# A change to a kernel

A Trainium2 kernel in raw Bass. Each change is traced through the code before it is run; then its result is given, and at the end why.

## The inputs

From the reference program:

~~~python
D_MODEL = 1024
BATCH = 1
SEQ = 512
DEPTH = 1
GRID_W = 64
CTX_LEN = 256
GLA_HEADS = 4
GLA_DK = 64
GLA_DV = 128
GLA_WIDTH = GLA_HEADS * GLA_DV
GATE_RANK = 16
GATE_NORMALIZER = 16.0
CHUNK = 64
POOL_WINDOWS = (2, 4, 8, 16)
POOL_GROUP = 128
POOL_WIDTH = POOL_GROUP * len(POOL_WINDOWS)
MIX_WIDTH = GLA_WIDTH + POOL_WIDTH
Q_COLS = GLA_HEADS * GLA_DK
K_COLS = GLA_HEADS * GLA_DK
V_COLS = GLA_WIDTH
G_COLS = GLA_WIDTH
A_COLS = 2 * GATE_RANK
P_COLS = POOL_WIDTH
OFF_K = Q_COLS
OFF_V = OFF_K + K_COLS
OFF_G = OFF_V + V_COLS
OFF_A = OFF_G + G_COLS
OFF_P = OFF_A + A_COLS
IN_COLS = OFF_P + P_COLS
N_GROUPS = 4
EXPERTS_PER_GROUP = 8
N_EXPERTS = N_GROUPS * EXPERTS_PER_GROUP
TOP_K_INNER = 2
D_EXPERT = 256
EPS = 1e-6
DEPTH_2 = 2
N_A_LAYERS = DEPTH_2 // 2
N_B_LAYERS = DEPTH_2 - N_A_LAYERS
GDN_HEADS = 8
GDN_DK = 128
GDN_DV = 128
GDN_KDIM = GDN_HEADS * GDN_DK
GDN_VDIM = GDN_HEADS * GDN_DV
QKV_DIM = 2 * GDN_KDIM + GDN_VDIM
CONV_WIDTH = 4
SB_HEADS = 8
def setup_inputs(seed=0):
    out = dict(first_inputs(seed))
    for name, value in second_inputs(seed + 1).items():
        if name != "x":
            out[name + "_2"] = value
    return out
def setup_inputs(seed=0):
    import zlib
    import numpy as np
    out = dict(_drawn_inputs(seed))
    spreads = {}
    factors = {'attn_norm_2': 5.377,
     'ffn_norm_2': 5.193,
     'gdn_o_gain_2': 8.0,
     'kv_norm_2': 23.134,
     'k_gain_2': 22.888,
     'sb_q_gain_2': 26.708}
    for name, (base, spread) in spreads.items():
        noise = np.random.default_rng([zlib.crc32(name.encode()), seed]).standard_normal(out[name].shape)
        drawn = base * np.exp(spread * noise) if base else spread * noise
        out[name] = __import__('jax').numpy.asarray(drawn.astype(out[name].dtype))
    for name, factor in factors.items():
        out[name] = (out[name] * factor).astype(out[name].dtype)
    return out
~~~

## The kernel

This version passes the check below. Parts that the changes do not touch are left out, as marked.

~~~python
from contextlib import ExitStack
import numpy as np
import concourse.bass as bass
from concourse import mybir
F32 = mybir.dt.float32
U8 = mybir.dt.uint8
F32R = mybir.dt.float32r
ALU = mybir.AluOpType
ACT = mybir.ActivationFunctionType
AX = mybir.AxisListType
P = 128
D = 1024
KT = D // P
T = 512
# ... lines 15 to 18 left out
SLOTS = 8
NEXP = 32
FF = 2816
FT = FF // P
HEADS = 8
# ... lines 24 to 26 left out
LEVELS = 6
# ... lines 28 to 37 left out
        self.at, n = {}, 0
# ... lines 39 to 88 left out
    blocks, at = [], {}
# ... lines 90 to 103 left out
def program(nc, xT, ctxT, stream, experts, small, params, heads8, wdec, table, windows, outT):
    with ExitStack() as ctx:
# ... lines 106 to 110 left out
        def over(name, shape, dt, below, skip=0):
            return nc.alloc_sbuf_tensor_at(name, shape, dt, offset=home[below] + skip)
# ... lines 113 to 141 left out
        block_in = [kept_sem(f"block_in{s}") for s in range(SLOTS)]
# ... lines 143 to 199 left out
        def norm(name, src, dst, gain, shift=None, n=T, also=None, loads=None):
            with ExitStack() as st:
                sq = sb(name + "_sq", [P, KT, n], on=st)
                rs = sb(name + "_rs", [P, n], on=st)
                squared, summed, root, scaled = (sem(name + s) for s in ("_squared", "_summed", "_root", "_scaled"))
# ... lines 205 to 249 left out
        mix = sb("mix", [P, KT, T], on=mixed)
# ... lines 251 to 281 left out
        cs_zero, cs_ready, squared, summed, root, row_kept, mod_turned, mod_ready, gready = (
# ... lines 283 to 288 left out
        wd_zero, wd_in, wa_rounded, wa_split, w_rounded, w_split = (
# ... lines 290 to 296 left out
        with nc.Block() as block:
# ... lines 298 to 459 left out
            def _(act):
# ... lines 461 to 490 left out
                def keep(out, bank, scale=1.0, width=T, rows=slice(0, P)):
                    act.activation(out, ps[rows, bank, 0:width], ACT.Copy, scale=scale).then_inc(kept_act, 1)
# ... lines 493 to 683 left out
        with nc.Block() as block:
# ... lines 685 to 689 left out
            def _(pe):
# ... lines 691 to 731 left out
                def outputs(t):
                    bank = OUT_BANK[t]
                    pe.wait_ge(sc_kept, 2 * t + 2)
                    for n in range(2):
# ... lines 736 to 739 left out
                        for d in range(2):
                            for cc in range(2):
                                for h in (2 * n, 2 * n + 1):
# ... lines 743 to 745 left out
                                    pe.matmul(ps[:, bank + h % 2, o:o + 64],
                                              SS[r, 2 * d + h // 2, 4 + c if d == 0 else 11 - c, :],
                                              qb[r, 2 * d + h // 2, c * 64:(c + 1) * 64], start=False, stop=False,
                                              skip_group_check=True)
# ... lines 750 to 824 left out
            def _(act):
# ... lines 826 to 837 left out
                def root(n):
# ... lines 839 to 863 left out
            def _(ve):
# ... lines 865 to 884 left out
                def gate(t):
                    ve.wait_ge(o_sq, t + 1)
                    ve.scalar_tensor_tensor(oT[:, :, tile_of(t)], oT[:, :, tile_of(t)], col("gla"), gs[:, :, tile_of(t)],
                                            ALU.mult, ALU.mult).then_inc(o_gated, 1)
# ... lines 889 to 923 left out
        def fast_project_out(name, act_in, first_block, gate, next_block, meanwhile=None, places=None):
            with ExitStack() as st:
# ... lines 926 to 930 left out
                a_rounded, a_split, w_rounded, used, added = (
# ... lines 932 to 1020 left out
        one = sb("one", [P, 8, TT, 1], on=moe)
# ... lines 1022 to 1064 left out
        sg = sb("sg", [P, 2, 256], on=moe)
# ... lines 1066 to 1085 left out
        with nc.Block() as block:
# ... lines 1087 to 1167 left out
            def _(pe):
# ... lines 1169 to 1212 left out
                for b in range(TT):
                    m = pe.matmul(ps[:, 5, (b + 1) * NEXP:(TT + 1) * NEXP], ones,
                                  chosen[:, b:b + 1, :].to_broadcast([P, TT - b, NEXP]), start=False, stop=False,
                                  skip_group_check=True)
# ... lines 1217 to 1314 left out
            def _(act):
# ... lines 1316 to 1369 left out
                for x in (ab_hi, ab_lo):
                    act.activation(x[:, :, 8:32], tab[:, 0:KT * 24].rearrange("p (k n) -> p k n", k=KT), ACT.Copy,
                                   scale=0.0).then_inc(ab_rounded, 1)
# ... lines 1373 to 1434 left out
            def _(ve):
# ... lines 1436 to 1513 left out
                key, place, base, less, over_, more, upto_, beyond_by = (ex_[:, n, :] for n in range(8))
# ... lines 1515 to 1628 left out
        Z = sb("Z", [P, HEADS, T], on=gdn)
# ... lines 1630 to 1640 left out
        rs = sb("g_rs", [P, 2, 2, T], on=st)
# ... lines 1642 to 1644 left out
        relay, h_rounded, h_split, w_rounded, w_split = (
            sem(n) for n in ("g_relay", "g_h_rounded", "g_h_split", "g_w_rounded", "g_w_split"))
        merged, x_ready, squared_x, mean_sum, rooted_x, inverted_x, inv_out, fin_kept, scaled_x = (
# ... lines 1648 to 1651 left out
        def part(x, t, h):
# ... lines 1653 to 1657 left out
        with nc.Block() as block:
# ... lines 1659 to 1787 left out
            def _(act):
# ... lines 1789 to 1806 left out
                def round_x(t):
                    act.wait_ge(scaled_x, 8 * t + 8)
                    act.activation(inv_fin[:, t * P:(t + 1) * P], ps[:, 6 + t % 2, P:2 * P], ACT.Copy
                                   ).then_inc(fin_kept, 1)
                    for h in range(2):
                        act.activation(part(g_hi, t, h), part(hn, t, h), ACT.Copy).then_inc(h_rounded, 1)
# ... lines 1813 to 1874 left out
            def _(ve):
# ... lines 1876 to 1936 left out
                def one_turn(t, before, final):
                    def convolve(u, j):
                        ve.wait_ge(blocks_done, t * 8 + BG + place_of(u, j) + 1)
                        x, raw = head((Q, K, V)[j], t, u), ps[:, 4 * u + j, :]
                        for w in range(3, -1, -1):
                            tap = par[:, bass.ds((t * 2 + u) * 4 + PARAMS.at["conv"][0] + 32 * j + w, 1)]
                            late = 3 - w
# ... lines 1944 to 1996 left out
        with nc.Block() as block:
# ... lines 1998 to 2015 left out
            def _(pe):
# ... lines 2017 to 2054 left out
                def level(p, lv):
                    last = lv == LEVELS
# ... lines 2057 to 2067 left out
                    for u in range(2):
                        tT = tT2[:, p % 2, u, :]
                        pe.wait_ge(S["m_copy"][u], COPIES * p + (COPIES if last else 2 * lv))
# ... lines 2071 to 2102 left out
            def _(act):
                def exp_rows(p, u):
# ... lines 2105 to 2108 left out
                    act.activation(er[:, u, :], dm[:, u, :], ACT.Exp).then_inc(S["exprow"][u], 1)
                def exps(p, u):
                    act.wait_ge(S["diff"][u], 2 * p + 2)
                    act.activation(dm[:, u, :], dm[:, u, :], ACT.Exp).then_inc(S["expd"][u], 1)
# ... lines 2113 to 2132 left out
                def keep_result(p, u):
                    h = 2 * p + u
                    act.wait_ge(S["fin_done"][u], p + 1)
                    for n, keep in enumerate((V, K)):
                        act.activation(keep[:, h, :], ps[:, 4 * u + 2 + n, :], ACT.Copy).then_inc(S["fin_kept"][u], 1)
# ... lines 2138 to 2140 left out
                act.activation(flat(last_rs), flat(last_rs), ACT.Ln).then_inc(last_logs, 1)
                act.wait_ge(last_logs, 1)
                act.activation(flat(last_rs), flat(last_rs), ACT.Exp, scale=-0.5).then_inc(last_inverse, 1)
# ... lines 2144 to 2187 left out
            def _(ve):
# ... lines 2189 to 2247 left out
                for part in (difference, decays, read_products, first_level):
                    for u in range(2):
                        part(0, u)
# ... lines 2251 to 2298 left out
        eps_set, n_sum, n_root, n_inv, a_done, w_rounded, used, added = (
            sem(f"on_{n}") for n in ("eps_set", "sum", "root", "inv", "a_done", "w_rounded", "used", "added"))
        n_back, z_scaled, x_ready, x_rounded, x_split = (
            [sem(f"on_{n}{g}") for g in range(2)] for n in ("back", "z_scaled", "x_ready", "x_rounded", "x_split"))
# ... lines 2303 to 2308 left out
        t_places = (over("t_hhi", [P, KT, T], F32R, "St"), over("t_hlo", [P, KT, T], F32R, "Z"),
                    over("t_act", [P, FT, T], F32, "mix"), over("t_sq", [P, KT, T], F32, "hn"),
# ... lines 2311 to 2319 left out
        HT = T // 2
        x_first = (over("s_xhi", [P, 4, 4, HT], F32R, "St"), over("s_xlo", [P, 4, 4, HT], F32R, "Z"))
        x_more = over("s_xmore", [P, 4, 4, HT], F32R, "tab",
                      -(-(home["tab"] + 4 * TABLES["level"].start - 128) // 256) * 256 + 128 - home["tab"])
        x_last = over("s_xlast", [P, 2, 4, HT], F32R, "St", 18432)
        s_w = (over("s_wfirst", [P, 4, 2, 512], F32R, "hn"), over("s_wlast", [P, 3, 2, 512], F32R, "KD"))
        x_raw = (over("s_xraw", [P, 4, 4, HT], F32, "Z"), over("s_xlraw", [P, 2, 4, HT], F32, "St", 18432),
                 over("s_xmraw", [P, 4, 4, HT], F32, "tab",
# ... lines 2328 to 2353 stand in the diff
                return s_w[0][:, o, rest, :] if o < 4 else s_w[1][:, o - 4, rest, :]
            def x_hi(o):
                return x_first[0][:, o, :, :] if o < 4 else x_more[:, o - 4, :, :]
            def x_lo(o):
                return x_first[1][:, o, :, :] if o < 4 else x_last[:, o - 4, :, :] if o < 6 else x_more[:, 3, :, :]
            def x_of(o):
                return x_raw[0][:, o, :, :] if o < 4 else x_raw[1][:, o - 4, :, :] if o < 6 else x_raw[2][:, 3, :, :]
            def raw_w(o):
                return s_raw[0][:, o, 1, :] if o < 4 else s_raw[1][:, o - 4, 1, :]
            def out_of(p, o):
                return ps[:, 4 - 4 * (p % 2) + BANKS[o], 0:HT]
            def block(n, which, i):
                b = B0 + 2 * n + which
                return b % SLOTS, at(16 * (b // SLOTS + 1), i, 4)
            def weights(n, which, half):
                return ring[:, (B0 + 2 * n + which) % SLOTS, half * 512:(half + 1) * 512]
            def tensor(pe):
# ... lines 2371 to 2407 stand in the diff
                    pe.wait_ge(a_split, f + 1)
                    for n in PLACES:
                        if f == 0:
                            pe.wait_ge(act_ready, 4 + (FT - 1 if n >= 4 else FT))
                        c = slice(n * P, (n + 1) * P)
                        m = three(pe, ps[:, n, :], d_w[:, f % 2, 0, c], d_w[:, f % 2, 1, c],
                                  a_hi[:, f % 2, :], a_lo[:, f % 2, :], f == 0, f == FT - 1)
                        if f == FT - 1:
                            m.then_inc(last_row, 1)
                    if f < FT - 1:
                        m.then_inc(row_done, 1)
            def round_down(act, f):
# ... lines 2420 to 2426 stand in the diff
            def rest_of_down(ve, f):
                ve.wait_ge(w_rounded, 7 * FT + f + 1)
                ve.tensor_tensor(d_w[:, f % 2, 1, :], ring[:, (B1 + f) % SLOTS, :], d_w[:, f % 2, 0, :].bitcast(F32),
                                 ALU.subtract).then_inc(blocks_done, 1)
            def round_row(act, f):
# ... lines 2432 to 2438 stand in the diff
                ve.wait_ge(act_ready, 4 + f + 1)
                ve.tensor_tensor(act_[:, f, :], act_[:, f, :], rs[:, :], ALU.mult).then_inc(u_scaled, 1)
            def rest_of_row(ve, f):
                ve.wait_ge(a_rounded, f + 1)
# ... lines 2443 to 2449 stand in the diff
                act.activation(raw_of(k), res[:, k, :].rearrange("p (h t) -> p h t", h=2), ACT.Copy, scale=gain
                               ).then_inc(x_ready, 1)
                if k < 4:
                    act.activation(x_hi(0)[:, k, :], res[:, k, 0:HT], ACT.Copy, scale=gain).then_inc(x_rounded, 1)
            def square_tile(act, k):
# ... lines 2455 to 2524 stand in the diff
                    if f + 1 < FT and f + 1 >= 2:
                        round_down(act, f + 1)
            def gpsimd(pool):
                pool.wait_ge(squared, 1)
                for k in range(1, KT):
                    pool.wait_ge(squared, k + 1)
                    if k > 1:
                        pool.wait_ge(added_up, k - 1)
                    pool.tensor_tensor(sg[:, 0, :], sg[:, 0, :], sg[:, 1 + (k - 1) % 3, :], ALU.add
                                       ).then_inc(added_up, 1)
            def form_x(ve, out, one, two, part):
                ve.tensor_tensor(x_of(out)[:, part, :], x_of(one)[:, part, :], x_of(two)[:, part, :], ALU.subtract).then_inc(x_formed, 1)
            def rest_of_x(ve, o, rounded, part=slice(0, 4)):
                ve.wait_ge(x_rounded, rounded)
# ... lines 2539 to 2569 stand in the diff
                    m.then_inc(blocks_done, 2)
# ... lines 2571 to 2684 stand in the diff
                        rest_of_row(ve, f)
                        if f + 1 < FT:
                            scale_row(ve, f + 1)
                    if f + 1 < FT and f + 1 >= 2:
                        rest_of_down(ve, f + 1)
                for n, place in enumerate(PLACES):
                    ve.wait_ge(last_row, n + 1)
                    ve.tensor_tensor(res[:, place, :], ps[:, place, :], res[:, place, :], ALU.add
                                     ).then_inc(added, 1)
                    if beside is not None and n:
# ... lines 2695 to 2697 left out
        def last_heads(row_done, last_row, came):
            (copied, squared, summed, mean_read, rooted, inverted, normed, v_kept, h_rounded, h_split, w_rounded,
             used) = (sem(f"sb_{n}") for n in ("copied", "squared", "summed", "mean_read", "rooted", "inverted",
                                               "normed", "v_kept", "h_rounded", "h_split", "w_rounded", "used"))
# ... lines 2702 to 2704 left out
            kv_hi = over("t_kvhi", [P, KT, T], F32R, "mix")
# ... lines 2706 to 2719 left out
            def tensor(pe):
# ... lines 2721 to 2726 left out
                for n in range(TILES):
# ... lines 2728 to 2735 left out
                    x_hi, x_lo = (h_hi, h_lo) if n < HEADS else (kv_hi, kv_lo)
                    for i, k in enumerate(PLACES if n == 0 else range(KT)):
# ... lines 2738 to 2740 left out
                        m = three(pe, bank(n), w_hi[:, n % 2, c], w_lo[:, n % 2, c],
                                  x_hi[:, k, :], x_lo[:, k, :], i == 0, i == KT - 1)
# ... lines 2743 to 2756 left out
            def gpsimd(pool):
                pool.wait_ge(blocks_done, B2)
                for n in range(2):
                    pool.wait_ge(w_rounded, n + 1)
# ... lines 2761 to 2768 left out
            def round_block(act, n):
                s = (B2 + n) % SLOTS
                act.wait_ge(block_in[s], 16 * ((B2 + n) // SLOTS + 1))
                if n == 0:
                    act.wait_ge(row_done, FT - 1)
                if n == 1:
                    act.wait_ge(last_row, KT)
                act.activation(w_hi[:, n % 2, :], ring[:, s, :], ACT.Copy).then_inc(w_rounded, 1)
            def round_tile(act, n):
                k = PLACES[n]
                act.wait_ge(came, n + 1)
                act.activation(h_hi[:, k, :], res[:, k, :], ACT.Copy, scale=col("attn", KT + k)).then_inc(h_rounded, 1)
            def scalar(act):
                def round_kv(part):
# ... lines 2783 to 2785 left out
                def root(n):
                    act.wait_ge(mean_read, n + 1)
                    act.activation(roots[n % 8], roots[n % 8], ACT.Sqrt).then_inc(rooted, 1)
# ... lines 2789 to 2794 left out
                for n in range(BLOCKS):
# ... lines 2796 to 2808 left out
                    if n == 5:
                        act.wait_ge(x_column, 2)
                        act.activation(x_inv[:, :, 0], x_inv[:, :, 0], ACT.Sqrt).then_inc(x_rooted, 1)
# ... lines 2812 to 2814 left out
                for n in range(0, 8, 2):
                    act.activation(mix[:, n, :], ps[:, n, :], ACT.Copy, scale=x_inv[:, n // 2, :]).then_inc(v_kept, 1)
# ... lines 2817 to 2821 left out
            def vector(ve):
# ... lines 2823 to 2839 left out
                def rest_of_block(n):
                    ve.wait_ge(w_rounded, n + 1)
                    ve.tensor_tensor(w_lo[:, n % 2, :], ring[:, (B2 + n) % SLOTS, :], w_hi[:, n % 2, :].bitcast(F32),
                                     ALU.subtract).then_inc(blocks_done, 1)
                def normalise(n):
                    dst, gain = (Q, col("qgain")) if n < HEADS else (K, col("kgain"))
                    ve.wait_ge(rooted, n + 1)
                    ve.reciprocal(roots[n % 8], roots[n % 8]).then_inc(inverted, 1)
# ... lines 2848 to 2852 left out
                for n in range(BLOCKS):
# ... lines 2854 to 2860 left out
                    if n == 6:
                        ve.wait_ge(x_rooted, 1)
                        ve.reciprocal(x_inv[:, :, 0], x_inv[:, :, 0]).then_inc(x_rooted, 1)
# ... lines 2864 to 2874 left out
                for n in range(1, 8, 2):
                    ve.tensor_scalar(mix[:, n, :], ps[:, n, :], x_inv[:, n // 2, :], None, ALU.mult).then_inc(v_kept, 1)
# ... lines 2877 to 2880 left out
        with nc.Block() as block:
# ... lines 2882 to 2885 left out
            def _(pe):
# ... lines 2887 to 2935 left out
                for n in range(KT):
                    pe.wait_ge(blocks_done, BGO + n + 1)
                    for k in range(KT):
                        c = slice(k * P, (k + 1) * P)
                        if n == 0:
                            pe.wait_ge(x_split[k // 4], TT)
# ... lines 2942 to 2947 left out
            def _(ve):
# ... lines 2949 to 2963 left out
                def invert(n):
                    rows = slice(32 * n, 32 * n + 8)
                    ve.wait_ge(n_root, n + 1)
                    ve.reciprocal(nrm[rows, :], nrm[rows, :]).then_inc(n_inv, 1)
                def scale_z(n, g):
                    ve.wait_ge(n_back[g], n + 1)
                    if n:
                        ve.wait_ge(x_ready[g], n)
                    ve.scalar_tensor_tensor(tz[:, hs(g), :], Z[:, hs(g), chunk(n)], col("ogain"),
                                            four_heads(ps[:, 6 + g, :]), ALU.mult, ALU.mult).then_inc(z_scaled[g], 1)
                def rest_of_block(n):
                    ve.wait_ge(w_rounded, n + 1)
# ... lines 2976 to 2991 left out
                last = TT - 1
                rest_of_block(0)
                invert(last)
                for g in range(2):
                    scale_z(last, g)
                    ve.wait_ge(z_scaled[g], last + 1)
                    ve.wait_ge(o_kept2[g], last + 1)
                    ve.tensor_tensor(Q[:, hs(g), chunk(last)], Q[:, hs(g), chunk(last)], tz[:, hs(g), :], ALU.mult
                                     ).then_inc(x_ready[g], 1)
                for g in range(2):
                    ve.wait_ge(x_rounded[g], last + 1)
# ... lines 3003 to 3028 left out
            def _(act):
# ... lines 3030 to 3035 left out
                def round_x(n):
                    for g in range(2):
                        act.wait_ge(x_ready[g], n + 1)
                        act.activation(a_hi[:, hs(g), chunk(n)], Q[:, hs(g), chunk(n)], ACT.Copy
                                       ).then_inc(x_rounded[g], 1)
# ... lines 3041 to 3083 left out
        with nc.Block() as block:
            @block.tensor
            def _(pe):
                def scores(h):
# ... lines 3088 to 3090 left out
                    for a in range(TT):
                        own = slice(a * P, (a + 1) * P)
                        pe.matmul(z[:, own], K[:, h, own], Q[:, h, own], start=a == 0, stop=False,
                                  skip_group_check=True)
                        if a < TT - 1:
                            at, wide = SIDE[a]
                            pe.matmul(z[:, at:at + wide], K[:, h, own], Q[:, h, T - wide:T], start=a < 2, stop=False,
                                      skip_group_check=True)
# ... lines 3099 to 3120 left out
                def values(h):
# ... lines 3122 to 3125 left out
                    for a in range(TT):
                        own = slice(a * P, (a + 1) * P)
                        m = pe.matmul(out[:, own], V[:, a, h, :], att[:, h % 2, own], start=a == 0, stop=False,
                                      skip_group_check=True)
# ... lines 3130 to 3143 left out
            def _(act):
# ... lines 3145 to 3155 left out
                def weights(h):
                    act.wait_ge(rest_done, h + 1)
                    if h >= 2:
                        act.wait_ge(o_done, h - 1)
                    act.activation(att[:, h % 2, :], packed_ps(h), ACT.Exp).then_inc(att_done, 1)
                def keep(h):
                    act.wait_ge(o_done, h + 1)
                    act.activation(Q[:, h, :], ps[:, 6 + h % 2, :], ACT.Copy).then_inc(o_kept, 1)
# ... lines 3164 to 3194 left out
        a_rounded, a_split, w_rounded, used, added, stored = (
# ... lines 3196 to 3309 left out
~~~

## The check

Each version is built for the chip and then run in the instruction-level simulator with its race detector on. The run must end, and the outputs must be finite and agree with the reference within bounds. A version can fail by a data race, a semaphore race, a deadlock, NaN or inf, wrong values, a read of memory that it has not written, or a refusal by the build. The simulator fills memory that was never written with NaN and refuses most reads of bytes that still belong to an earlier tile.

## Change 1, to the kernel above

~~~diff
--- before.py
+++ after.py
@@ -2328,26 +2328,28 @@
                       -(-(home["tab"] + 4 * TABLES["level"].start - 128) // 256) * 256 + 128 - home["tab"]))
         s_raw = (over("s_wfraw", [P, 4, 2, 512], F32, "hn"), over("s_wlraw", [P, 3, 2, 512], F32, "KD"))
         d_w = over("d_w", [P, 2, 2, 1024], F32R, "hn")
-        s_v = over("s_v", [P, 3, HT], F32, "mix", 4 * FT * T)
         def feed_forward(layer, came_used, came):
             act_, rs, a_hi, a_lo = (t_places[n] for n in (2, 4, 5, 6))
             sg = hctx[:, :, :].rearrange("p (a b) t -> p a (b t)", b=2)
             B0 = STREAM[f"gu{layer}"].start
             B1 = STREAM[f"down{layer}"].start
             names = ("x_ready", "x_formed", "x_rounded", "x_split", "squared", "added_up", "summed", "root",
-                     "formed", "w_rounded", "w_split", "product", "p_copied", "v_made", "u_made", "g_made",
+                     "formed", "w_rounded", "w_split", "product", "moved", "u_made",
                      "g_scaled", "silu", "u_scaled", "act_ready", "a_rounded", "a_split", "row_done", "last_row",
                      "added")
             (x_ready, x_formed, x_rounded, x_split, squared, added_up, summed, root,
-             formed, w_rounded, w_split, product, p_copied, v_made, u_made, g_made,
+             formed, w_rounded, w_split, product, moved, u_made,
              g_scaled, silu_done, u_scaled, act_ready, a_rounded, a_split, row_done, last_row,
              added) = (sem(f"ff_{n}{layer}") for n in names)
             TURN = 4
             turns = (FT - 2) // TURN
-            A11, A21S, S2, S3, A12, S4, A22 = range(7)
-            BANKS = (0, 1, 2, 3, 0, 1, 3)
-            X_SPLIT = (1, 4, 5, 6, 7, 8, 9)
-            p1, q_sum, w_sum = (s_v[:, n, :] for n in range(3))
+            A11, S2, S3, S1, A12, S4, A22 = range(7)
+            B11, T2, T3, T1, B21, B22, T4 = range(7)
+            BANKS = (0, 1, 3, 2, 0, 2, 3)
+            ROUNDED = (1, 4, 2, 3, 5, 6, 7)
+            def done(p, o):
+                return max(7 * p, 1) if o == 0 else 7 * p + 7 + (p < FT - 1) if o == 6 else 7 * p + 1 + o
+            X_SPLIT = (1, 4, 6, 7, 8, 9, 10)
             def at(count, i, each):
                 return count if i is None else i * (TURN * each) + count
             def w_of(o, rest):
@@ -2371,37 +2373,42 @@
                 def times(p, o, i=None):
                     if o == 0:
                         pe.wait_ge(act_ready, at(p + 3, i, 1))
-                    if o in (0, 1):
-                        pe.wait_ge(w_split, at(6 * p + o + 1, i, 6))
-                    if o == 2:
+                        pe.wait_ge(w_split, at(6 * p + 1, i, 6))
+                    if o == 1:
                         pe.wait_ge(w_split, at(6 * p + 5, i, 6))
-                    if o == 4:
-                        pe.wait_ge(p_copied, at(p + 1, i, 1))
+                        pe.wait_ge(moved, at(2 * p + 1, i, 2))
+                    if o == 3:
+                        pe.wait_ge(moved, at(2 * p + 2, i, 2))
                     if o == 5:
                         pe.wait_ge(w_split, at(6 * p + 6, i, 6))
-                        pe.wait_ge(v_made, at(2 * p + 2, i, 2))
+                        pe.wait_ge(u_made, at(2 * p + 1, i, 2))
                     if o == 6:
                         pe.wait_ge(blocks_done, at(B0 + 2 * p + 2, i, 2))
-                        pe.wait_ge(u_made, at(2 * p + 1, i, 2))
                     for k in range(4):
                         c = slice(k * P, (k + 1) * P)
                         for last, w, x in ((0, 0, x_hi(o)), (0, 1, x_hi(o)), (1, 0, x_lo(o))):
-                            m = pe.matmul(out_of(p, o), w_of(o, w)[:, c], x[:, k, :], start=k == 0 and o < 4 and w < 1
-                                          and not last, stop=k == 3 and last == 1, skip_group_check=o >= 4)
+                            m = pe.matmul(out_of(p, o), w_of(o, w)[:, c], x[:, k, :], start=k == 0 and o in (0, 2) and w < 1
+                                          and not last, stop=k == 3 and last == 1, skip_group_check=o not in (0, 2))
                     m.then_inc(product, 1)
-                for o in range(7):
+                def one_pair(p, i=None):
+                    for o in range(1, 6):
+                        times(p, o, i)
+                    times(p + 1, 0, i)
+                    times(p, 6, i)
+                for o in range(6):
                     pe.wait_ge(x_split, X_SPLIT[o])
                     times(0, o)
-                    if o == 1:
+                    if o == 4:
                         pe.wait_ge(added_up, KT - 1)
                         pe.matmul(ps[:, 3, :], ones, sg[:, 0, :], start=True, stop=True).then_inc(summed, 1)
+                times(1, 0)
+                pe.wait_ge(x_split, X_SPLIT[6])
+                times(0, 6)
+                pe.wait_ge(root, 1)
                 with pe.Fori(0, turns) as i:
                     for q in range(TURN):
-                        if q == 0:
-                            pe.wait_ge(root, 1)
-                        for o in range(7):
-                            times(1 + q, o, i)
-                for o in range(7):
+                        one_pair(1 + q, i)
+                for o in range(1, 7):
                     times(FT - 1, o)
                 for f in range(FT):
                     pe.wait_ge(blocks_done, B1 + f + 1)
@@ -2420,7 +2427,7 @@
                 b = B1 + f
                 act.wait_ge(block_in[b % SLOTS], 16 * (b // SLOTS + 1))
                 if f < 2:
-                    act.wait_ge(product, 7 * (FT - 1) + 2 * f + 2)
+                    act.wait_ge(product, done(FT - 1, 1 if f == 0 else 3))
                 else:
                     act.wait_ge(row_done, f - 1)
                 act.activation(d_w[:, f % 2, 0, :], ring[:, b % SLOTS, :], ACT.Copy).then_inc(w_rounded, 1)
@@ -2432,7 +2439,7 @@
                 if f >= 2:
                     act.wait_ge(row_done, f - 1)
                 else:
-                    act.wait_ge(product, 7 * (FT - 1) + S4 + 1)
+                    act.wait_ge(product, done(FT - 1, S4))
                 act.wait_ge(u_scaled, f + 1)
                 act.activation(a_hi[:, f % 2, :], act_[:, f, :], ACT.Copy).then_inc(a_rounded, 1)
             def scale_row(ve, f):
@@ -2443,7 +2450,7 @@
                 ve.tensor_tensor(a_lo[:, f % 2, :], act_[:, f, :], a_hi[:, f % 2, :].bitcast(F32),
                                  ALU.subtract).then_inc(a_split, 1)
             def raw_of(k):
-                return x_raw[0][:, 0:4:3, k, :] if k < 4 else x_raw[1][:, 0:2, k - 4, :]
+                return x_raw[0][:, 0:3:2, k, :] if k < 4 else x_raw[1][:, 0:2, k - 4, :]
             def scale_tile(act, k):
                 act.wait_ge(came, k + 1)
                 gain = col("ffn", 8 * layer + k)
@@ -2455,70 +2462,83 @@
                 if k >= 4:
                     act.wait_ge(added_up, k - 3)
                 act.activation(sg[:, k and 1 + (k - 1) % 3, :], res[:, k, :], ACT.Square).then_inc(squared, 1)
+            def round_x(act, o, formed_, part=slice(0, 4)):
+                act.wait_ge(x_formed, formed_)
+                act.activation(x_hi(o)[:, part, :], x_of(o)[:, part, :], ACT.Copy).then_inc(x_rounded, 1)
             def scalar_beside(act, n):
                 scale_tile(act, n)
                 square_tile(act, n)
+                if n == 3:
+                    for o in (A11, S3, S1, S2):
+                        round_w(act, 0, o)
+                if n == 4:
+                    round_x(act, T1, 1)
+                if n == 5:
+                    round_x(act, T2, 2, slice(0, 2))
+                    round_x(act, T3, 4, slice(0, 2))
             def round_w(act, n, o, i=None):
                 if o == A11:
                     act.wait_ge(block_in[block(n, 0, i)[0]], block(n, 0, i)[1])
-                if o in (A21S, S2, S3, S4):
-                    act.wait_ge(formed, at(4 * n + (A21S, S2, S3, S4).index(o) + 1, i, 4))
+                if o in (S3, S1, S2, S4):
+                    act.wait_ge(formed, at(4 * n + (S3, S1, S2, S4).index(o) + 1, i, 4))
                 if o in (A11, A12, A22) and n:
-                    act.wait_ge(product, at(7 * (n - 1) + o + 1, i, 7))
+                    act.wait_ge(product, at(done(n - 1, o), i, 7))
                 src = {A11: weights(n, 0, 0), A12: weights(n, 0, 1), A22: weights(n, 1, 1)}.get(o)
-                act.activation(w_of(o, 0), raw_w(o) if src is None else src, ACT.Copy
-                               ).then_inc(w_rounded, 1)
-            def copy_first(act, p, i=None):
-                act.wait_ge(product, at(7 * p + 1, i, 7))
-                act.activation(p1, out_of(p, 0), ACT.Copy).then_inc(p_copied, 1)
+                act.activation(w_of(o, 0), raw_w(o) if src is None else src, ACT.Copy).then_inc(w_rounded, 1)
+            def start_second(act, p, i=None):
+                act.wait_ge(product, at(done(p, 0), i, 7))
+                act.activation(out_of(p, 1), out_of(p, 0), ACT.Copy).then_inc(moved, 1)
+            def start_third(act, p, i=None):
+                act.wait_ge(product, at(done(p, 1), i, 7))
+                act.activation(out_of(p, 3), out_of(p, 1), ACT.Copy).then_inc(moved, 1)
             def gate(act, p, i=None):
                 act.wait_ge(g_scaled, at(2 * p + 2, i, 2))
                 act.activation(sg[:, p % 4, :], sg[:, p % 4, :], ACT.Silu).then_inc(silu_done, 1)
             def scalar(act):
-                def round_x(o, formed_, part=slice(0, 4)):
-                    act.wait_ge(x_formed, formed_)
-                    act.activation(x_hi(o)[:, part, :], x_of(o)[:, part, :], ACT.Copy
-                                   ).then_inc(x_rounded, 1)
-                def one_pair(p, i=None):
-                    copy_first(act, p, i)
-                    for o in range(5):
+                def one_pair(p, i=None, late=False):
+                    start_third(act, p, i)
+                    for o in (A11, S3, S1, S2, A12):
                         round_w(act, p + 1, o, i)
-                    gate(act, p, i)
-                    for o in range(5, 7):
-                        round_w(act, p + 1, o, i)
-                for o in range(4):
-                    round_w(act, 0, o)
-                round_x(1, 1)
+                    if not late:
+                        gate(act, p, i)
+                    round_w(act, p + 1, S4, i)
+                    start_second(act, p + 1, i)
+                    round_w(act, p + 1, A22, i)
+                    if late:
+                        gate(act, p, i)
                 scalar_beside(act, KT - 2)
-                round_x(2, 2, slice(0, 3))
+                round_x(act, T2, 5, slice(2, 3))
                 scale_tile(act, KT - 1)
-                round_x(2, 5, slice(3, 4))
+                start_second(act, 0)
+                round_x(act, T2, 7, slice(3, 4))
+                square_tile(act, KT - 1)
+                round_x(act, T3, 9, slice(2, 4))
                 act.wait_ge(came_used, KT)
-                round_w(act, 0, 4)
-                square_tile(act, KT - 1)
-                round_x(3, 7)
-                copy_first(act, 0)
-                round_w(act, 0, 5)
-                round_x(4, 7)
-                round_w(act, 0, 6)
-                round_x(5, 7)
+                round_w(act, 0, A12)
+                round_x(act, B21, 9)
+                round_w(act, 0, S4)
+                start_third(act, 0)
+                round_x(act, B22, 9)
+                round_w(act, 0, A22)
+                round_x(act, T4, 9)
                 act.wait_ge(root, 1)
-                act.activation(rs[:, :], rs[:, :], ACT.Sqrt).then_inc(root, 1)
-                round_x(6, 7)
-                for o in range(5):
+                act.activation(rs[:, :], rs[:, :], ACT.Ln).then_inc(root, 1)
+                act.wait_ge(root, 2)
+                act.activation(rs[:, :], rs[:, :], ACT.Exp, scale=-0.5).then_inc(root, 1)
+                for o in (A11, S3, S1, S2, A12, S4):
                     round_w(act, 1, o)
+                start_second(act, 1)
+                round_w(act, 1, A22)
                 gate(act, 0)
-                for o in range(5, 7):
-                    round_w(act, 1, o)
                 with act.Fori(0, turns) as i:
                     for q in range(TURN):
                         one_pair(1 + q, i)
-                copy_first(act, FT - 1)
+                start_third(act, FT - 1)
                 for f in range(2):
                     round_down(act, f)
+                gate(act, FT - 1)
                 for f in range(2):
                     round_row(act, f)
-                gate(act, FT - 1)
                 for f in range(1, FT):
                     if f >= 2:
                         round_row(act, f)
@@ -2539,31 +2559,24 @@
                 ve.tensor_tensor(x_lo(o)[:, part, :], x_of(o)[:, part, :],
                                  x_hi(o)[:, part, :].bitcast(F32), ALU.subtract).then_inc(x_split, 1)
             def form(ve, n, o, i=None):
-                place = raw_w(o)
-                if o == A21S:
+                if n:
+                    ve.wait_ge(product, at(done(n - 1, o), i, 7))
+                if o == S3:
                     s, v = block(n, 1, i)
                     ve.wait_ge(block_in[s], v)
-                    if n:
-                        ve.wait_ge(product, at(7 * (n - 1) + A21S + 1, i, 7))
+                    one, two, op = weights(n, 0, 0), weights(n, 1, 0), ALU.subtract
+                if o == S1:
                     one, two, op = weights(n, 1, 0), weights(n, 1, 1), ALU.add
                 if o == S2:
-                    ve.wait_ge(formed, at(4 * n + 1, i, 4))
-                    if n:
-                        ve.wait_ge(product, at(7 * (n - 1) + S2 + 1, i, 7))
-                    one, two, op = raw_w(A21S), weights(n, 0, 0), ALU.subtract
-                if o == S3:
-                    if n:
-                        ve.wait_ge(product, at(7 * (n - 1) + S3 + 1, i, 7))
-                    one, two, op = weights(n, 0, 0), weights(n, 1, 0), ALU.subtract
+                    ve.wait_ge(formed, at(4 * n + 2, i, 4))
+                    one, two, op = raw_w(S1), weights(n, 0, 0), ALU.subtract
                 if o == S4:
-                    ve.wait_ge(formed, at(4 * n + 2, i, 4))
-                    if n:
-                        ve.wait_ge(product, at(7 * (n - 1) + S4 + 1, i, 7))
+                    ve.wait_ge(formed, at(4 * n + 3, i, 4))
                     one, two, op = weights(n, 0, 1), raw_w(S2), ALU.subtract
-                ve.tensor_tensor(place, one, two, op).then_inc(formed, 1)
+                ve.tensor_tensor(raw_w(o), one, two, op).then_inc(formed, 1)
             def rest_of_w(ve, n, o, i=None):
                 src = {A11: weights(n, 0, 0), A12: weights(n, 0, 1), A22: weights(n, 1, 1)}.get(o)
-                ve.wait_ge(w_rounded, at(7 * n + o + 1, i, 7))
+                ve.wait_ge(w_rounded, at(7 * n + ROUNDED[o], i, 7))
                 m = ve.tensor_tensor(w_of(o, 1), raw_w(o) if src is None else src,
                                      w_of(o, 0).bitcast(F32), ALU.subtract)
                 if o == A22:
@@ -2571,114 +2584,129 @@
                 else:
                     m.then_inc(w_split, 1)
             def vector_beside(ve, n):
+                if n == 3:
+                    s, v = block(0, 0, None)
+                    ve.wait_ge(block_in[s], v)
+                    for o in (S3, S1, S2):
+                        form(ve, 0, o)
+                    for o in (A11, S3, S1):
+                        rest_of_w(ve, 0, o)
                 if n == 4:
                     ve.wait_ge(x_ready, 4)
-                    form_x(ve, 1, 3, 0, slice(0, 4))
-                    rest_of_x(ve, 0, 4)
-                if n == KT - 3:
-                    s, v = block(0, 0, None)
-                    ve.wait_ge(block_in[s], v)
-                    for o in (A21S, S2, S3):
-                        form(ve, 0, o)
-                    for o in (A11, A21S, S3):
-                        rest_of_w(ve, 0, o)
-                if n == KT - 2:
-                    ve.wait_ge(x_ready, KT - 1)
+                    form_x(ve, T1, T3, B11, slice(0, 4))
+                    rest_of_x(ve, B11, 4)
+                if n == 5:
+                    part = slice(0, 2)
+                    ve.wait_ge(x_ready, 6)
                     ve.wait_ge(x_formed, 1)
-                    form_x(ve, 2, 5, 1, slice(0, 3))
-                    form_x(ve, 3, 5, 3, slice(0, 3))
+                    form_x(ve, T2, B22, T1, part)
                     ve.wait_ge(x_formed, 2)
-                    form_x(ve, 6, 4, 2, slice(0, 3))
-                    rest_of_x(ve, 1, 5, slice(0, 3))
-                    rest_of_x(ve, 2, 6, slice(0, 3))
+                    form_x(ve, T4, B21, T2, part)
+                    form_x(ve, T3, B22, T3, part)
+                    rest_of_x(ve, T2, 6, part)
+                if n == 6:
+                    part = slice(2, 3)
+                    ve.wait_ge(x_ready, 7)
+                    form_x(ve, T2, B22, T1, part)
+                    ve.wait_ge(x_formed, 5)
+                    form_x(ve, T4, B21, T2, part)
+                    rest_of_x(ve, T2, 8, part)
             def vector(ve, beside=None):
                 def row_of(p, i, a, b):
                     return act_[:, p, a:b] if i is None else flat(act_[:, bass.ds(i * TURN + p, 1), a:b])
-                def first_sums(p, i=None):
-                    ve.wait_ge(p_copied, at(p + 1, i, 1))
-                    ve.wait_ge(product, at(7 * p + 3, i, 7))
-                    ve.tensor_tensor(q_sum, p1, out_of(p, 2), ALU.add).then_inc(v_made, 1)
-                    ve.wait_ge(v_made, at(2 * p + 1, i, 2))
-                    ve.tensor_tensor(w_sum, q_sum, out_of(p, 1), ALU.add).then_inc(v_made, 1)
                 def up_late(p, i=None):
-                    ve.wait_ge(v_made, at(2 * p + 2, i, 2))
-                    ve.wait_ge(product, at(7 * p + 4, i, 7))
-                    ve.tensor_tensor(row_of(p, i, HT, T), w_sum, out_of(p, 3), ALU.add).then_inc(u_made, 1)
+                    ve.wait_ge(product, at(done(p, 3), i, 7))
+                    ve.tensor_tensor(row_of(p, i, HT, T), out_of(p, 3), out_of(p, 2), ALU.add).then_inc(u_made, 1)
                 def gate_early(p, i=None):
-                    ve.wait_ge(product, at(7 * p + 5, i, 7))
+                    ve.wait_ge(product, at(done(p, 4), i, 7))
                     ve.tensor_tensor(sg[:, p % 4, 0:HT], out_of(p, 0), rs[:, 0:HT], ALU.mult).then_inc(g_scaled, 1)
                 def gate_late(p, i=None):
-                    ve.wait_ge(product, at(7 * p + 6, i, 7))
-                    ve.tensor_tensor(sg[:, p % 4, HT:T], q_sum, out_of(p, 1), ALU.add).then_inc(g_made, 1)
-                    ve.wait_ge(g_made, at(p + 1, i, 1))
-                    ve.tensor_tensor(sg[:, p % 4, HT:T], sg[:, p % 4, HT:T], rs[:, HT:T], ALU.mult
-                                     ).then_inc(g_scaled, 1)
+                    ve.wait_ge(product, at(done(p, 5), i, 7))
+                    ve.tensor_tensor(sg[:, p % 4, HT:T], out_of(p, 5), rs[:, HT:T], ALU.mult).then_inc(g_scaled, 1)
                 def up_early(p, i=None):
-                    ve.wait_ge(product, at(7 * p + 7, i, 7))
-                    ve.tensor_tensor(row_of(p, i, 0, HT), q_sum, out_of(p, 3), ALU.add).then_inc(u_made, 1)
+                    ve.wait_ge(product, at(done(p, 6), i, 7))
+                    ve.tensor_tensor(row_of(p, i, 0, HT), out_of(p, 1), out_of(p, 6), ALU.add).then_inc(u_made, 1)
                 def gated(p, i=None):
                     ve.wait_ge(u_made, at(2 * p + 2, i, 2))
                     ve.wait_ge(silu_done, at(p + 1, i, 1))
                     ve.tensor_tensor(row_of(p, i, 0, T), row_of(p, i, 0, T), sg[:, p % 4, :], ALU.mult
                                      ).then_inc(act_ready, 1)
-                def one_pair(p, i=None):
+                def one_pair(p, i=None, late=False):
                     rest_of_w(ve, p + 1, A11, i)
-                    form(ve, p + 1, A21S, i)
-                    first_sums(p, i)
-                    form(ve, p + 1, S2, i)
-                    rest_of_w(ve, p + 1, A21S, i)
-                    up_late(p, i)
                     form(ve, p + 1, S3, i)
                     rest_of_w(ve, p + 1, S3, i)
-                    gate_early(p, i)
+                    up_late(p, i)
+                    form(ve, p + 1, S1, i)
+                    form(ve, p + 1, S2, i)
+                    rest_of_w(ve, p + 1, S1, i)
+                    if not late:
+                        gate_early(p, i)
                     rest_of_w(ve, p + 1, A12, i)
-                    gate_late(p, i)
+                    if not late:
+                        gate_late(p, i)
                     form(ve, p + 1, S4, i)
                     rest_of_w(ve, p + 1, S2, i)
                     rest_of_w(ve, p + 1, S4, i)
                     up_early(p, i)
                     rest_of_w(ve, p + 1, A22, i)
+                    if late:
+                        ve.wait_ge(root, 3)
+                        gate_early(p, i)
+                        gate_late(p, i)
                     gated(p, i)
                 ve.sem_inc(act_ready, 4)
-                last = slice(3, 4)
+                last, half = slice(3, 4), slice(2, 4)
+                form(ve, 0, S4)
+                rest_of_w(ve, 0, A12)
+                rest_of_w(ve, 0, S2)
                 ve.wait_ge(x_ready, KT)
-                form_x(ve, 2, 5, 1, last)
-                ve.wait_ge(x_formed, 5)
-                form_x(ve, 6, 4, 2, last)
-                rest_of_x(ve, 1, 5, last)
-                rest_of_x(ve, 2, 7, last)
-                form_x(ve, 3, 5, 3, last)
-                rest_of_w(ve, 0, A12)
-                form(ve, 0, S4)
-                rest_of_w(ve, 0, S2)
-                rest_of_x(ve, 3, 8)
+                form_x(ve, T2, B22, T1, last)
+                ve.wait_ge(x_formed, 7)
+                form_x(ve, T4, B21, T2, last)
+                rest_of_x(ve, T2, 9, last)
+                form_x(ve, T3, B22, T3, half)
+                rest_of_x(ve, T3, 7, slice(0, 2))
+                rest_of_x(ve, T3, 10, half)
+                rest_of_x(ve, T1, 5)
+                rest_of_x(ve, B21, 11)
                 rest_of_w(ve, 0, S4)
-                rest_of_x(ve, 4, 9)
+                rest_of_x(ve, B22, 12)
+                up_late(0)
+                rest_of_w(ve, 0, A22)
+                rest_of_x(ve, T4, 13)
                 ve.wait_ge(summed, 1)
                 ve.tensor_scalar(rs[:, :], ps[:, 3, :], 1.0 / D, EPS, ALU.mult, ALU.add).then_inc(root, 1)
-                rest_of_w(ve, 0, A22)
-                rest_of_x(ve, 5, 10)
-                rest_of_x(ve, 6, 11)
-                ve.wait_ge(root, 2)
-                ve.reciprocal(rs[:, :], rs[:, :]).then_inc(root, 1)
+                rest_of_w(ve, 1, A11)
+                form(ve, 1, S3)
+                rest_of_w(ve, 1, S3)
+                form(ve, 1, S1)
+                form(ve, 1, S2)
+                rest_of_w(ve, 1, S1)
+                rest_of_w(ve, 1, A12)
+                form(ve, 1, S4)
+                rest_of_w(ve, 1, S2)
+                rest_of_w(ve, 1, S4)
+                up_early(0)
+                rest_of_w(ve, 1, A22)
                 ve.wait_ge(root, 3)
-                one_pair(0)
+                gate_early(0)
+                gate_late(0)
+                gated(0)
                 with ve.Fori(0, turns) as i:
                     for q in range(TURN):
                         one_pair(1 + q, i)
                 p = FT - 1
                 for f in range(2):
                     scale_row(ve, f)
-                first_sums(p)
                 up_late(p)
                 for f in range(2):
                     rest_of_down(ve, f)
                 gate_early(p)
                 gate_late(p)
+                up_early(p)
+                gated(p)
                 for f in range(2):
                     rest_of_row(ve, f)
-                up_early(p)
-                gated(p)
                 scale_row(ve, 2)
                 for f in range(1, FT):
                     if f >= 2:
~~~

### Trace

1. Hunks in order.
 - Constants: `s_v` is removed. Products become A11, S2, S3, S1, A12, S4, A22 on `BANKS = (0, 1, 3, 2, 0, 2, 3)`. `ROUNDED` and `done` are new, `X_SPLIT` has new values, and `moved` replaces `p_copied`, `v_made` and `g_made`.
 - `tensor`: new waits, `start` only for o in (0, 2), and product (p+1, 0) issued before (p, 6).
 - `round_down`, `round_row`: waits use `done`.
 - `raw_of`: slots 0 and 2 instead of 0 and 3.
 - `scalar_beside`, `round_w`, `start_second`, `start_third`, `scalar`: new ScalarE order, PSUM-to-PSUM copies, and an Ln/Exp root.
 - `form`, `vector_beside`, `vector`: new VectorE order; the up sums read PSUM directly.

2. Does `done` match PE order? (0,0)=1, (0,1..5)=2..6, (1,0)=7, (0,6)=8, (1,1)=9. `done(1,1)` = 7+1+1 = 9 and `done(0,6)` = 7+7+1-6... recomputed: p=0 gives 0+7+1 = 8, which agrees. FT = 22 and turns = 5, so the loop covers pairs 1..20. Middle: (10,0)=70, (9,6)=71, (10,1)=72, and `done(10,1)` = 72. Last: (21,0)=147, (20,6)=148, (21,1)=149, (21,6)=154, and `done(21,6)` = 147+7 = 154. The loop adds 4·7 = 28 per trip, matching `at`.

3. Does `moved` match? ScalarE issues second(0)=1, third(0)=2, second(1)=3; each loop pair adds third(p)=2p+2 and second(p+1)=2p+3; third(21)=44 comes last. PE waits 2p+1 before o=1 and 2p+2 before o=3. These agree.

4. Counts of weight pieces. ScalarE rounds A11, S3, S1, S2, A12, S4, A22 as 1..7. By index, `ROUNDED` gives A11 1, S2 4, S3 2, S1 3, A12 5, S4 6, A22 7. `w_split` goes A11, S3, S1, A12, S2, S4 = 1..6. PE's waits of 6p+1, 6p+5 and 6p+6 cover the pieces used.

5. Counts of the x pieces. `x_formed`: T1 1 (n=4); T2, T4, T3 at 2, 3, 4 (n=5); T2, T4 at 5, 6 (n=6); in `vector`, T2 7, T4 8, T3 9. `x_rounded`: four from `scale_tile`, then T1 5, T2 6, T3 7, T2 8, T2 9, T3 10, B21 11, B22 12, T4 13. `x_split`: B11 1, T2 2 to 4, T3 5 and 6, T1 7, B21 8, B22 9, T4 10, as `X_SPLIT` says. The totals agree; the interleaving is still to be tested.

6. Do the two queues meet at the end of the preamble? ScalarE after tile 6: `round_x(act, T2, 5, slice(2, 3))`, `scale_tile(act, KT - 1)`, `start_second(act, 0)`, `round_x(act, T2, 7, slice(3, 4))`, `square_tile`, `round_x(act, T3, 9, slice(2, 4))`, `act.wait_ge(came_used, KT)`, and only then `round_w(act, 0, A12)`.
 VectorE at the same place: `form(ve, 0, S4)`, `rest_of_w(ve, 0, A12)`, `rest_of_w(ve, 0, S2)`, `ve.wait_ge(x_ready, KT)`, `form_x(ve, T2, B22, T1, last)`.

7. Values there. `form(ve, 0, S4)` waits `formed` >= 3; S3, S1 and S2 were formed in `vector_beside` n=3, so it goes. `rest_of_w(ve, 0, A12)` waits `w_rounded` >= 7·0 + ROUNDED[4] = 5. ScalarE has given four, from `for o in (A11, S3, S1, S2)` at n=3. The fifth is `round_w(act, 0, A12)`.
 ScalarE reaches `round_x(act, T2, 7, ...)`, which waits `x_formed` >= 7. VectorE has given 6 (step 5); the seventh is the `form_x(ve, T2, B22, T1, last)` three statements behind the blocked `rest_of_w`.

8. Can anything else release either side? `w_rounded` is raised only by `round_w` and `round_down`, both on ScalarE behind the blocked wait; `x_formed` only by `form_x` on VectorE; GpSimd's printed body raises `added_up` alone. The Trainium skill's PSUM page calls the ScalarE and VectorE queues strict FIFO, so neither passes its wait. `start_second(act, 0)` in between needs only product (0,0), whose waits are met, so ScalarE does arrive at the block. The old order called `form_x(ve, 2, 5, 1, last)` before `rest_of_w(ve, 0, A12)`, so it had no such cycle. The left-out lines at the calls cannot reorder statements inside these two functions. This is a cycle on every schedule.

9. New operands. `up_late` has `out_of(p, 3), out_of(p, 2)` as its inputs, both in PSUM, and so does `up_early` with `out_of(p, 1), out_of(p, 6)`. The Trainium skill (PSUM) says a VectorE instruction may take at most one PSUM tensor input; given two, the second reads as zeros with no error. So this is wrong arithmetic on the chip, or a refusal if the builder checks it. The skill describes no build refusal of it, and no printed line shows such a check.

10. The copies into banks 1 and 2 are accumulated on with `start` false. The skill says such a matmul adds only where the bit is set. For p=0 that is banks 5 and 6, whose bits depend on the previous phase's matmuls, left out here; not decidable, and met after step 8's block for o=3 at least.

11. Root: `root` goes 1 (VectorE), 2 (Ln), 3 (Exp), and VectorE waits 3 before `gate_early(0)`. PE waits `root` 1 before the loop, since bank 3 is reused by (1,2). Both close.

12. Ranking. The cycle of step 8 holds on every schedule: VectorE waits for `w_rounded` 5 and ScalarE for `x_formed` 7, each produced behind the other's wait. The double PSUM read is a second fault, which would precede only if the builder refuses it; otherwise its values are never reached, because `up_late(0)` lies behind the stuck wait. The forecast is a run that stops in the first feed-forward preamble.

Verdict before the run: it deadlocks (chance of passing: 3 in 100).

### Result

The version was refused by the build.

~~~text
AssertionError: tensor_tensor: in0 and in1 cannot both be in PSUM; an instruction reads at most one non-scalar input from PSUM (copy one to SBUF first)
  line 2975, in program: @block.vector
  line 3040, in _: ff0.vector(ve, heads.vector_beside)
  line 2674, in vector: up_late(0)
  line 2619, in up_late: ve.tensor_tensor(row_of(p, i, HT, T), out_of(p, 3), out_of(p, 2), ALU.add).then_inc(u_made, 1)
~~~

## Trying a fix

Step 9 found this: `up_late(0)` in `ff0.vector` passes `out_of(p, 3)` and `out_of(p, 2)`, and `tensor_tensor` refuses both `in0` and `in1` in PSUM. `up_early` repeats the slip. A repair copies one term into the `act_` row; step 8's cycle also needs VectorE's statements reordered.

~~~diff
--- before.py
+++ after.py
@@ -2335,9 +2335,9 @@
             B1 = STREAM[f"down{layer}"].start
             names = ("x_ready", "x_formed", "x_rounded", "x_split", "squared", "added_up", "summed", "root",
-                     "formed", "w_rounded", "w_split", "product", "moved", "u_made",
+                     "formed", "w_rounded", "w_split", "product", "moved", "u_copied", "u_made",
                      "g_scaled", "silu", "u_scaled", "act_ready", "a_rounded", "a_split", "row_done", "last_row",
                      "added")
             (x_ready, x_formed, x_rounded, x_split, squared, added_up, summed, root,
-             formed, w_rounded, w_split, product, moved, u_made,
+             formed, w_rounded, w_split, product, moved, u_copied, u_made,
              g_scaled, silu_done, u_scaled, act_ready, a_rounded, a_split, row_done, last_row,
              added) = (sem(f"ff_{n}{layer}") for n in names)
@@ -2617,5 +2617,7 @@
                 def up_late(p, i=None):
                     ve.wait_ge(product, at(done(p, 3), i, 7))
-                    ve.tensor_tensor(row_of(p, i, HT, T), out_of(p, 3), out_of(p, 2), ALU.add).then_inc(u_made, 1)
+                    ve.tensor_copy(row_of(p, i, HT, T), out_of(p, 2)).then_inc(u_copied, 1)
+                    ve.wait_ge(u_copied, at(2 * p + 1, i, 2))
+                    ve.tensor_tensor(row_of(p, i, HT, T), row_of(p, i, HT, T), out_of(p, 3), ALU.add).then_inc(u_made, 1)
                 def gate_early(p, i=None):
                     ve.wait_ge(product, at(done(p, 4), i, 7))
@@ -2626,5 +2628,7 @@
                 def up_early(p, i=None):
                     ve.wait_ge(product, at(done(p, 6), i, 7))
-                    ve.tensor_tensor(row_of(p, i, 0, HT), out_of(p, 1), out_of(p, 6), ALU.add).then_inc(u_made, 1)
+                    ve.tensor_copy(row_of(p, i, 0, HT), out_of(p, 1)).then_inc(u_copied, 1)
+                    ve.wait_ge(u_copied, at(2 * p + 2, i, 2))
+                    ve.tensor_tensor(row_of(p, i, 0, HT), row_of(p, i, 0, HT), out_of(p, 6), ALU.add).then_inc(u_made, 1)
                 def gated(p, i=None):
                     ve.wait_ge(u_made, at(2 * p + 2, i, 2))
@@ -2657,7 +2661,4 @@
                 ve.sem_inc(act_ready, 4)
                 last, half = slice(3, 4), slice(2, 4)
-                form(ve, 0, S4)
-                rest_of_w(ve, 0, A12)
-                rest_of_w(ve, 0, S2)
                 ve.wait_ge(x_ready, KT)
                 form_x(ve, T2, B22, T1, last)
@@ -2669,4 +2670,7 @@
                 rest_of_x(ve, T3, 10, half)
                 rest_of_x(ve, T1, 5)
+                rest_of_w(ve, 0, A12)
+                form(ve, 0, S4)
+                rest_of_w(ve, 0, S2)
                 rest_of_x(ve, B21, 11)
                 rest_of_w(ve, 0, S4)
~~~

Each sum now reads one PSUM operand, and its row copy is ordered by two `u_copied` counts per pair. Moving the three weight statements lets VectorE give `x_formed` 7 to 9 before it needs `w_rounded` 5, and puts `form(ve, 0, S4)` behind `came_used`. The recounted waits close. Risks are the written-bits of banks 5 and 6, the earlier use of `hn` and `St` beside the previous phase, and left-out lines. Chance of passing: 66 in 100.

The patched version passed the check.

The run confirms that the build accepts both sums and that the patched version ends with values in bounds in the simulator; it was not run on a chip. The patch cures the operand fault: one term really moves to SBUF. It gives up the single-instruction sums, adding two VectorE copies per pair, and the early place of three weight statements. No run tested that move alone. The feared written-bits of banks 5 and 6 caused no failure here. The lines that leave those bits are left out, so on this point the patch rests on the run and not on the printed code.

## Why change 1 failed

The deciding rule is in the message and on the Trainium skill's PSUM page: a VectorE instruction takes at most one tensor input from PSUM. Before the change, `p1`, `q_sum` and `w_sum` lay in `s_v`, in SBUF, so each sum read PSUM once.

The second rule, read from the code because no run reached it alone: in-order queues must not each wait for a count that the other gives later. The old order called `form_x` first.

On a chip. The build refuses this version, so no program exists and nothing reaches a chip.

The trace in hindsight. Step 9 found the deciding operands and left the refusal open, but step 12 ranked them second. Its forecast of a run that stops in the preamble, and the verdict of a deadlock, were false: no run began. Step 9 said "no printed line shows such a check" and step 12 made the operand fault conditional on it. The check's own list includes a refusal by the build, and the operands are fixed when the instruction is written, while the waits are met only in a run. A build refusal, where there is one, therefore precedes even a certain deadlock.

The cycle of steps 6 to 8 follows from the printed code, but no run showed it: the build stopped first. The patched version does not have it, because `rest_of_w(ve, 0, A12)` now comes after the last `form_x` calls. The trace also did not ask about `form(ve, 0, S4)`: the old order put it behind `rest_of_w(ve, 0, A12)`, and so behind ScalarE's wait on `came_used`, while change 1 put it in front. The patch restores that order. Whether the early write would race depends on left-out lines.

To carry over. When a change replaces an SBUF copy of a matmul result with a direct PSUM read, count the PSUM tensor inputs of each VectorE instruction that uses it; a pointer scalar does not count. Rank a second such input as a build refusal, ahead of any fault that needs the program to run.
